# A change to a kernel

A Trainium2 kernel in raw Bass. Each change is traced through the code before it is run; then its result is given, and at the end why.

## The inputs

From the reference program:

~~~python
D_MODEL = 1024
BATCH = 1
SEQ = 256
DEPTH = 2
GRID_W = 64
CTX_LEN = 256
CHUNK = 64
GLA_HEADS = 4
GLA_DK = 64
GLA_DV = 128
GLA_GATE_RANK = 16
GLA_GATE_TAU = 16.0
ATT_Q_HEADS = 8
ATT_KV_HEADS = 2
ATT_HEAD_DIM = 64
ATT_GROUP = ATT_Q_HEADS // ATT_KV_HEADS
ROPE_AXIS_DIM = ATT_HEAD_DIM // 2
ROPE_THETA = 10000.0
Q_BLOCK = 128
HGRN_HEADS = 8
HGRN_DF = 128
HGRN_DV = D_MODEL // HGRN_HEADS
D_FF = ((8 * D_MODEL + 3 * 256 - 1) // (3 * 256)) * 256
EVEN_SIZES = (GLA_HEADS * GLA_DK, GLA_HEADS * GLA_DK, GLA_HEADS * GLA_DV, GLA_HEADS * GLA_DV, 2 * GLA_GATE_RANK,
              ATT_Q_HEADS * ATT_HEAD_DIM, ATT_KV_HEADS * ATT_HEAD_DIM, ATT_KV_HEADS * ATT_HEAD_DIM)
ODD_SIZES = (HGRN_HEADS * HGRN_DF,) * 3 + (HGRN_HEADS * HGRN_DV,) * 2
EVEN_MIX = GLA_HEADS * GLA_DV + ATT_Q_HEADS * ATT_HEAD_DIM
ODD_MIX = HGRN_HEADS * HGRN_DV
N_EVEN = (DEPTH + 1) // 2
N_ODD = DEPTH // 2
EPS = 1e-6
ADA_CHUNKS = 6
H_A = 8
Q_LORA = 256
KV_LORA = 128
NOPE_DIM = 64
def setup_inputs(seed=0):
    out = dict(first_inputs(seed))
    for name, value in second_inputs(seed + 1).items():
        if name != "x":
            out[name + "_2"] = value
    return out
def setup_inputs(seed=0):
    import zlib
    import numpy as np
    out = dict(_drawn_inputs(seed))
    spreads = {}
    factors = {'norm_post_mix': 3.748,
     'norm_pre_ffn': 3.39,
     'norm_post_ffn': 4.23,
     'gla_b_gate': 8.0,
     'gla_out_norm': 5.585,
     'att_q_norm': 8.0,
     'att_k_norm': 8.0,
     'hgrn_lower_bounds': 8.0,
     'hgrn_out_norm': 6.597,
     'norm1_g_2': 8.0,
     'norm2_g_2': 6.705,
     'mla_q_norm_g_2': 8.0,
     'mla_w_uq_2': 4.082,
     'mla_kv_norm_g_2': 8.0,
     'mla_qn_g_2': 8.0,
     'mla_kn_g_2': 8.0,
     's5_a_re_f_2': 64.0,
     's5_a_im_f_2': 59.496,
     's5_b_re_f_2': 64.0,
     's5_b_im_f_2': 64.0,
     's5_c_re_f_2': 64.0,
     's5_c_im_f_2': 64.0,
     's5_log_dt_f_2': 64.0,
     's5_a_re_b_2': 64.0,
     's5_a_im_b_2': 59.832,
     's5_b_re_b_2': 64.0,
     's5_b_im_b_2': 64.0,
     's5_c_re_b_2': 64.0,
     's5_c_im_b_2': 64.0,
     's5_log_dt_b_2': 64.0}
    for name, (base, spread) in spreads.items():
        noise = np.random.default_rng([zlib.crc32(name.encode()), seed]).standard_normal(out[name].shape)
        drawn = base * np.exp(spread * noise) if base else spread * noise
        out[name] = jnp.asarray(drawn.astype(out[name].dtype))
    for name, factor in factors.items():
        out[name] = (out[name] * factor).astype(out[name].dtype)
    return out
~~~

## The kernel

This version passes the check below. Parts that the changes do not touch are left out, as marked.

~~~python
from contextlib import ExitStack
import itertools
import math
import numpy as np
import concourse.bass as bass
from concourse import mybir
F32 = mybir.dt.float32
F32R = mybir.dt.float32r
U8 = mybir.dt.uint8
ALU = mybir.AluOpType
ACT = mybir.ActivationFunctionType
AX = mybir.AxisListType
D = 1024
KT = 8
T = 512
TC = 256
# ... lines 17 to 59 left out
    def then_inc(self, sem, step):
        return self
# ... lines 62 to 80 left out
    def __init__(self, p, name, e, core=None, stage="start"):
        self.p, self.E, self.name, self.e, self.stage = p, p.E, name, e, stage
        self.core = {"seen": {}, "table": None, "turn": {}, "free": {}, "frees": {}} if core is None else core
        self.kind = stage.split(".")[-1]
        self.own = None
    def on(self, stage):
        return type(self)(self.p, self.name, self.e, self.core, stage)
    def sig(self, *key, bank=None):
        name = f"{self.kind}_{self.name}"
        n = self.E.up(name, (self.stage,) + key if key else None, 1)
        self.own = (name, n)
        if self.E.counting:
            self.E.ends[self.stage, self.name] = (name, n)
        if bank is not None:
            self.E.bank[(self.stage,) + key] = bank
        return self.E.sem(name), 1
    def wait_ge(self, *key, of=None):
        key = (of or self.stage,) + key if key else None
        if key is None:
            if self.own is not None:
                self._wait(*self.own)
            return None
        if key in self.E.at or not self.E.counting:
            self._wait(*self.E.at[key])
        return self.p.ps[self.E.bank[key]] if key in self.E.bank else None
# ... lines 106 to 117 left out
class Pe(Engine):
# ... lines 119 to 130 left out
    def take(self, lo=0, hi=8):
        i = lo + self.core["turn"].get((lo, hi), 0) % (hi - lo)
        self.core["turn"][lo, hi] = self.core["turn"].get((lo, hi), 0) + 1
# ... lines 134 to 141 left out
class Vec(Engine):
    def tt(self, out, a, b, op):
        return BLANK if self.e is None else self.e.tensor_tensor(out, a, b, op)
    def mul(self, out, a, b):
        return self.tt(out, a, b, ALU.mult)
# ... lines 147 to 150 left out
    def ts(self, out, a, s1, op0, s2=None, op1=None):
        if self.e is None:
            return BLANK
        return self.e.tensor_scalar(out, a, s1, None, op0) if op1 is None else self.e.tensor_scalar(out, a, s1, s2, op0, op1)
    def stt(self, out, a, s, b, op0, op1):
        return BLANK if self.e is None else self.e.scalar_tensor_tensor(out=out, in0=a, scalar=s, in1=b, op0=op0, op1=op1)
# ... lines 157 to 162 left out
    def rmax(self, out, a):
        return BLANK if self.e is None else self.e.reduce_max(out, a, AX.X)
    def scan(self, out, a, b, op=ALU.add):
        return BLANK if self.e is None else self.e.tensor_tensor_scan(out, a, b, 0.0, ALU.mult, op)
    def keep(self, out, mask, data):
        return BLANK if self.e is None else self.e.copy_predicated(out, mask, data)
class Act(Engine):
# ... lines 170 to 175 left out
    def act(self, out, a, func, scale=1.0, bias=0.0, accum=None):
        self.table(func)
        if self.e is None:
            return BLANK
        if accum is None:
            return self.e.activation(out, a, func, bias=bias, scale=scale)
        return self.e.activation(out, a, func, bias=bias, scale=scale, accum_out=accum)
    def copy(self, out, a, scale=None):
        if self.e is None:
            return BLANK
        return self.e.activation(out, a, ACT.Copy) if scale is None else self.e.activation(out, a, ACT.Copy, scale=scale)
# ... lines 187 to 207 left out
class Program:
    def __init__(self, nc, ctx, io):
# ... lines 210 to 215 left out
        self.X = sb("X", [128, KT, T])
        self.H = sb("H", [128, KT, T])
# ... lines 218 to 220 left out
        self.RW = sb("RW", [128, 512])
        self.RS = sb("RS", [128, T])
# ... lines 223 to 228 left out
        with ExitStack() as st:
            a = lambda n, shape, dt=F32: st.enter_context(nc.sbuf_tensor("sb_" + n, shape, dt))
            self.HP = a("HP", [128, 2, KT, T], F32R)
# ... lines 232 to 236 left out
    def room(self, at, *shape):
        return shaped(self.R, at, self.NW, shape)
# ... lines 239 to 248 left out
    def hp(self, k, n):
        return self.HP[:, 0, k, 0:n], self.HP[:, 1, k, 0:n]
# ... lines 251 to 265 left out
class Place:
    def __init__(self, room, at=0, end=None):
        self.room, self.at, self.end = room, at, end
    def __call__(self, *shape):
        v = self.room(self.at, *shape)
# ... lines 271 to 273 left out
def halves(n0):
    return [(w, a, b) for w, a, b in ((1, 0, TC), (0, TC, T)) if b > n0]
class Start:
    name = "begin.start"
    def __init__(self, p):
        self.p = p
        self.e, self.r = p.room(0, 32), p.room(32, 32)
        a, _ = VEC["c"]
        self.src = p.vec[:, a:a + 32]
    def sp(self, sp):
# ... lines 284 to 286 left out
        sp.dma(p.X[:, :, :], io["xT"]).then_inc(*sp.full("full_x", "x"))
    def act(self, act):
        act = act.on(self.name)
        act.wait_ge("vec")
        act.act(self.e, self.src, ACT.Exp, scale=-1.0).then_inc(*act.sig("exp"))
    def dve(self, dve):
# ... lines 293 to 296 left out
        dve.ts(self.e, self.e, 1.0, ALU.add).then_inc(*dve.sig())
# ... lines 298 to 306 left out
class Mods:
    def __init__(self, p, n, W, bias, blk, l, pre, post, pre2, post2, pause, bufs, more_bufs=None, kn=2):
# ... lines 309 to 311 left out
        self.bias = VEC[bias][0] + 48 * l
# ... lines 313 to 331 left out
    def wait_co(self, e, j):
        e.wait_ge("co", of=self.name(self.rows[j][0]))
# ... lines 334 to 348 left out
    def turn_pe(self, pe, r):
        p, e = self.p, pe.on(self.name(r))
        e.wait_ge("copied")
        for m in range(4):
            i = e.mm(p.ps[7][:, 128 * m:128 * m + 128], p.RW[:, 128 * m:128 * m + 128], p.c("ident"), True, True)
# ... lines 354 to 365 left out
    def copy_act(self, act, r):
# ... lines 367 to 370 left out
        e.copy(p.RW[:, :], p.ps[7][:, :]).then_inc(*e.sig("copied"))
    def act(self, act, parts=(0, 1, 2)):
        for r in parts:
            for _ in range((self.nq - 1) * (1 + self.pause) + 1):
                yield
            self.copy_act(act, r)
            for _ in range(self.pause):
                yield
            yield
            yield
            yield
    def cols_dve(self, dve, r):
# ... lines 383 to 385 left out
        bb = p.vec[:, self.bias + 16 * r:self.bias + 16 * r + 16].rearrange("p (j m) -> p m j", j=4)
# ... lines 387 to 390 left out
        for j, (part, idx, name, one) in enumerate(self.rows):
            for w in range(2):
                m = M[:, 8 * idx:8 * idx + 8, w]
                if part != r:
                    continue
                if name is not None:
                    i = e.stt(self.CO[:, j, w, :], m, one, p.v(name, 8 * self.l, 8), ALU.add, ALU.mult)
# ... lines 398 to 405 left out
            yield
class Norm:
    def __init__(self, p, stage, n0, j, shift, mods, x=None, context=None, two=False):
        self.p, self.stage, self.n0, self.j, self.shift, self.mods = p, stage, n0, j, shift, mods
        self.x, self.bank = x, 6 if x is None else 0 if x[0] != "odd.res" else 3
        self.context, self.two = context, two
        self.s0 = n0 if context is None else TC
    def coeffs(self, t, w):
        return self.mods.CO[:, self.j, w, t:t + 1], self.mods.M[:, 8 * self.shift + t, w:w + 1]
    def pe(self, pe):
        p, a = self.p, self.s0
        pe.vacant(self.bank)
        for t in range(1, KT, 2) if self.two else range(KT):
            pe.wait_ge("two" if self.two else "sq", t)
            at = t - 1 if self.two else t
            i = pe.mm(p.ps[self.bank][:, 0:T - a], p.c("ones"), p.H[:, at, a:T], at == 0, t == KT - 1)
        i.then_inc(*pe.sig("sumsq"))
        pe.until(self.bank, "lnsum")
    def pool(self, pool):
        if self.two:
            for t in range(1, KT, 2):
                pool.wait_ge("sq", t)
                a, b = self.p.H[:, t - 1, self.n0:T], self.p.H[:, t, self.n0:T]
                pool.add(a, a, b).then_inc(*pool.sig("two", t))
    def context_act(self, act):
        p, act = self.p, act.on(self.stage)
        act.wait_ge(*self.context[1:], of=self.context[0])
        for t in range(KT):
            act.act(p.H[:, t, 0:TC], p.X[:, t, 0:TC], ACT.Square).then_inc(*act.sig("csq", t))
    def context_pe(self, pe, ps):
        pe = pe.on(self.stage)
        for t in range(KT):
            pe.wait_ge("csq", t)
            i = pe.mm(ps[:, TC:T], self.p.c("ones"), self.p.H[:, t, 0:TC], t == 0, t == KT - 1)
        i.then_inc(*pe.sig("csum"))
    def context_root(self, act, ps):
        p, act = self.p, act.on(self.stage)
        act.wait_ge("csum")
        act.act(p.RS[:, 0:TC], ps[:, TC:T], ACT.Ln, scale=1.0 / D, bias=p.eps()).then_inc(*act.sig("clnsum"))
        act.wait_ge("clnsum")
        act.act(p.RS[:, 0:TC], p.RS[:, 0:TC], ACT.Exp, scale=-0.5).then_inc(*act.sig("crstd"))
    def head_act(self, act, meanwhile=None):
        p, a, rs = self.p, self.s0, self.p.RS[:, self.s0 - self.n0:T - self.n0]
        for t in range(KT):
            if self.x is not None:
                act.wait_ge(*self.x[1:], t, of=self.x[0])
            act.act(p.H[:, t, a:T], p.X[:, t, a:T], ACT.Square).then_inc(*act.sig("sq", t))
# ... lines 453 to 455 left out
        act.act(rs, p.ps[self.bank][:, 0:T - a], ACT.Ln, scale=1.0 / D, bias=p.eps()).then_inc(*act.sig("lnsum"))
        act.wait_ge()
        act.act(rs, rs, ACT.Exp, scale=-0.5).then_inc(*act.sig("rstd"))
    def act_shift(self, act, t):
        p, n0 = self.p, self.n0
        act.wait_ge("xn", t)
        for w, a, b in halves(n0):
            sc, sh = self.coeffs(t, w)
            i = act.act(p.H[:, t, a:b], p.H[:, t, a:b], ACT.Identity, scale=sc, bias=sh)
# ... lines 465 to 476 left out
    def dve_one(self, dve, t):
        p, n0, n = self.p, self.n0, T - self.n0
        dve.mul(p.H[:, t, n0:T], p.X[:, t, n0:T], p.RS[:, 0:n]).then_inc(*dve.sig("xn", t))
    def dve_shift(self, dve, t):
        p, n0 = self.p, self.n0
        self.mods.wait_co(dve, self.j)
        dve.wait_ge("xn", t)
        for w, a, b in halves(n0):
            sc, sh = self.coeffs(t, w)
            i = dve.ts(p.H[:, t, a:b], p.H[:, t, a:b], sc, ALU.mult, sh, ALU.add)
# ... lines 487 to 490 left out
            self.dve_one(dve, t)
    def act_part(self, act, k):
        p, n0, n = self.p, self.n0, T - self.n0
        act.wait_ge("h", k)
# ... lines 495 to 500 stand in the diff
        self.head_act(act, lambda e: pieces.norm_act(e, 0))
# ... lines 502 to 516 stand in the diff
            if t:
                self.dve_part(dve, t - 1)
            if t == 2:
                pieces.norm_dve(dve, 1)
            if t == 4:
# ... lines 522 to 528 stand in the diff
        self.bank = 0 if down.banks is None else 4
        self.late = 6 if n0 == 0 else 8
        self.context = None
    def pe(self, pe):
        p, n, pe = self.p, T - self.n0, pe.on(self.name)
# ... lines 534 to 550 left out
    def gate_act(self, act, t):
# ... lines 552 to 555 left out
        for w, a, b in halves(self.n0):
# ... lines 557 to 559 left out
    def gate_dve(self, dve, t):
# ... lines 561 to 563 left out
        for w, a, b in halves(self.n0):
            a, b = a - self.n0, b - self.n0
            i = dve.ts(Y[:, t, a:b], y[:, a:b], self.mods.CO[:, self.j, w, t:t + 1], ALU.mult)
        i.then_inc(*dve.sig("gated", t))
    def act(self, act):
        p, n0, n, act = self.p, self.n0, T - self.n0, act.on(self.name)
        for t in range(KT):
            if self.down.add:
                act.wait_ge("y", t)
            else:
                act.wait_ge("sum", self.down.c, t, of=self.src)
            act.act(self.sq[:, t, 0:n], self.src_of(t), ACT.Square).then_inc(*act.sig("sq", t))
        for t in range(4, self.late):
            self.gate_act(act, t)
        act.wait_ge("sumsq")
        rs = p.RS[:, n0:T]
        act.act(rs, p.ps[self.bank][:, 0:n], ACT.Ln, scale=1.0 / D, bias=p.eps()).then_inc(*act.sig("lnsum"))
        act.wait_ge("lnsum")
        act.act(rs, rs, ACT.Exp, scale=-0.5).then_inc(*act.sig("rstd"))
        for t in range(self.late, KT):
            self.gate_act(act, t)
        if self.context is not None:
            self.context.context_root(act, p.ps[self.bank])
    def add_up(self, dve, t):
        n = T - self.n0
        first = [g[0] for g in self.groups if t in g][0]
        dve.wait_ge("sq", t)
        if first != t:
            if t - first > 1:
                dve.wait_ge("added", t - 1)
            dve.add(self.sq[:, first, 0:n], self.sq[:, first, 0:n], self.sq[:, t, 0:n]).then_inc(*dve.sig("added", t))
    def block(self, e, t):
        p, n0, Y = self.p, self.n0, self.down.Y
        e.wait_ge("rstd")
        e.wait_ge("gated", t)
        e.mul(Y[:, t, :], Y[:, t, :], p.RS[:, n0:T]).then_inc(*e.sig("yn", t))
        e.wait_ge("yn", t)
        e.add(p.X[:, t, n0:T], p.X[:, t, n0:T], Y[:, t, :]).then_inc(*e.sig("x", t))
    def dve(self, dve):
# ... lines 603 to 609 left out
                dve.add(Y[:, t, :], ps, Y[:, t, :]).then_inc(*dve.sig("y", t))
            if t >= 2:
                self.add_up(dve, t - 2)
        self.add_up(dve, KT - 2)
        self.add_up(dve, KT - 1)
# ... lines 615 to 625 stand in the diff
        self.begun = False
        self.slots = [n % 2 for n in range(len(loads))] if slots is None else slots
        for n, (size, _) in enumerate(loads):
            self.list += [(n, c, c + 1024 >= size) for c in range(0, size, 1024)]
        self.last = [max(x for x, piece in enumerate(self.list) if piece[0] == n) for n in range(len(loads))]
    def sp(self, sp, beside=None, first=0):
        for n in range(first, len(self.loads)):
# ... lines 633 to 715 left out
def tokens4_pe(p, pe, pieces, u):
    bs = []
    for k in range(KT):
# ... lines 719 to 724 left out
        for a in range(4):
# ... lines 726 to 728 left out
            i = pe.mm3(ps[:, :], [p.HP[:, z, k, 128 * a:128 * a + 128] for z in range(2)], [z[:, c:c + 512] for z in w], k == 0, k == KT - 1)
# ... lines 730 to 737 left out
def narrow_pe(p, pe, pieces, u, blocks):
    bs = []
    for k in range(KT):
# ... lines 741 to 745 left out
        for a, (kind, c0, m, at, _) in enumerate(blocks):
# ... lines 747 to 750 left out
            if kind == "tokens":
                i = pe.mm3(ps[:, 0:m], [p.HP[:, z, k, 128 * at:128 * at + 128] for z in range(2)], cut, k == 0, k == KT - 1)
# ... lines 753 to 762 left out
class Down:
    def __init__(self, p, c, kt, n, x, bufs, Y, add=False, last=False, resid=None, banks=None):
        self.p, self.c, self.kt, self.n, self.x, self.bufs, self.Y, self.add, self.last, self.resid = p, c, kt, n, x, bufs, Y, add, last, resid
# ... lines 766 to 770 left out
    def row_pe(self, pe, k, y, ts=tuple(range(KT))):
# ... lines 772 to 775 left out
        for t in ts:
            at, x, first = self.at(t), self.bufs[k % len(self.bufs)], k == 0
            if first and self.banks is None:
                pe.vacant(t)
            elif first and t % 2 == 0:
                pe.vacant(self.banks[t // 2])
                at, x = p.ps[self.banks[t // 2]], p.hp(k, T)
            i = pe.mm3(at, [z[:, 128 * t:128 * t + 128] for z in w], x, first and (self.banks is None or t % 2 == 0), last)
# ... lines 784 to 806 left out
    def act(self, act, ahead, ready):
        for k in range(3):
            self.act_part(act, k, ready)
        for k in range(self.kt):
            next(ahead)
            self.act_part(act, k + 3, ready)
        self.end_act(act)
    def end_act(self, act):
        if not self.last and not self.resid:
# ... lines 816 to 818 left out
    def dve_part(self, dve, k):
        if k < self.kt:
            hi, lo = self.bufs[k % len(self.bufs)]
            dve.wait_ge("xhi", self.c, k)
            dve.sub(lo, self.x(k), hi.bitcast(F32)).then_inc(*dve.sig("xp", self.c, k))
# ... lines 824 to 830 left out
    def end_dve(self, dve):
        p = self.p
        if self.resid:
            n0, j, mods = self.resid
            mods.wait_co(dve, j)
            for t in range(KT):
                ps = dve.wait_ge("sum", self.c, t)
                for w, a, b in halves(n0):
                    i = dve.stt(p.X[:, t, a:b], ps[:, a - n0:b - n0], mods.CO[:, j, w, t:t + 1], p.X[:, t, a:b], ALU.mult, ALU.add)
# ... lines 840 to 844 left out
class OutProj:
    def __init__(self, p, n, W, MIX, n0, norm, mods, order, ready, prior=None, free=None, banks=None):
        self.p, self.name, self.n0, self.ready = p, f"{n}.out", n0, ready
        nt = T - n0
        self.pieces = Pieces(p, self.name, out_loads(W, order))
        self.pieces.prior, self.pieces.free = prior, free
        self.down = Down(p, 0, KT, nt, lambda k: MIX[:, order[k], :], [p.hp(k, nt) for k in range(KT)], p.room2(0, KT, nt),
                         last=norm, resid=None if norm else (n0, 1, mods), banks=banks)
        self.resid = Resid(p, f"{n}.res", self.down, self.name, n0, 1, mods, p.H) if norm else None
# ... lines 854 to 867 left out
    def row_pe(self, pe, k):
        ts = tuple(range(KT)) if k or self.down.banks else (3, 4, 5, 0, 1, 2, 6, 7)
        self.down.row_pe(pe.on(self.name), k, k, ts)
    def pe(self, pe, k0=0):
        for k in range(k0, KT):
            self.row_pe(pe, k)
        if self.resid:
            self.resid.pe(pe)
    def act(self, act, x0, k0):
        for k in range(KT):
            self.some_act(act, [k] if k >= x0 else [], [k] if k >= k0 else [])
        self.down.end_act(act.on(self.name))
        if self.resid:
            self.resid.act(act)
    def dve(self, dve, x0, k0):
# ... lines 883 to 885 left out
        if self.resid:
            self.resid.dve(dve)
class Swiglu:
    def __init__(self, p, l, n0, x, mods, prep=None):
        self.p, self.name, self.x, self.n0, self.n, self.prep = p, f"ffn{l}.up", x, n0, T - n0, prep
# ... lines 891 to 895 left out
        if prep:
            prep.room(place(1024), place(768), place(512))
        Y = p.H[:, :, n0:T]
# ... lines 899 to 912 left out
        self.resid = Resid(p, f"ffn{l}.res", self.down, self.name, n0, 3, mods, self.G)
# ... lines 914 to 924 left out
    def pe(self, pe):
# ... lines 926 to 932 left out
        self.resid.pe(pe)
    def act(self, act):
        n, e = self.n, act.on(self.name)
        self.norm.flow_act(e, self.pieces)
        ahead = self.pieces.act_ahead(e)
        for c, (a, b) in enumerate(self.parts):
            for g in range(a // 2, b // 2):
                for _ in range(4):
                    next(ahead)
                for m in range(2):
                    ps = e.wait_ge("out", g, 2 * m)
                    if g:
                        e.wait_ge("taken", g - 1, 2 * m + 1)
                    e.act(self.tmp[m], ps[:, 0:n], ACT.Silu).then_inc(*e.sig("taken", g, 2 * m))
            if self.down.c == c:
                e.table(ACT.Ln)
                if self.resid.context is not None:
                    self.resid.context.context_act(act)
            self.downs[c].act(e, ahead, lambda e, k, a=a: e.wait_ge("taken", (a + k) // 2, 2 * (k % 2) + 1))
        self.resid.act(act)
    def dve(self, dve):
# ... lines 954 to 966 left out
                    ps = e.wait_ge("out", g, 2 * m + 1)
                    e.mul(self.G[:, 2 * g + m - a, :], ps[:, 0:n], self.tmp[m]).then_inc(*e.sig("taken", g, 2 * m + 1))
            self.downs[c].dve(e, ahead)
        if self.prep:
# ... lines 971 to 977 stand in the diff
        n, io = self.n, p.io
        self.cut = (0, 16, 32) if n0 == 0 else (0, 32)
        place = Place(p.room2)
        self.G = place(self.cut[1], n)
        if prep:
            prep.room(place(1024), place(768), p.RW[:, :])
# ... lines 984 to 992 left out
        self.downs = [Down(p, c, b - a, n, lambda k: self.G[:, k, :], [p.xp(i, n) for i in range(4)], None, resid=(n0, 3, mods))
# ... lines 994 to 1011 left out
    def act(self, act):
        n, e = self.n, act.on(self.name)
        self.norm.flow_act(e, self.pieces)
        ahead = self.pieces.act_ahead(e)
        for c, (a, b) in enumerate(self.parts):
            for g in range(a // 4, b // 4):
                for _ in range(4):
                    next(ahead)
                if c and g == a // 4:
                    e.wait_ge("xp", c - 1, self.downs[c - 1].kt - 1)
                for m in range(4):
                    ps = e.wait_ge("out", g, m)
                    e.act(self.G[:, 4 * g + m - a, :], ps[:, 0:n], ACT.Relu).then_inc(*e.sig("taken", g, m))
            self.downs[c].act(e, ahead, lambda e, k, a=a: e.wait_ge("squared", a + k))
# ... lines 1026 to 1038 left out
    def pool(self, pool):
        e = pool.on(self.name)
        self.norm.pool(e)
        for c, (a, b) in enumerate(self.parts):
            for f in range(a, b):
                x = self.G[:, f - a, :]
                e.wait_ge("taken", f // 4, f % 4)
                e.mul(x, x, x).then_inc(*e.sig("squared", f))
class Projections:
    FIRST = (0, 2, 4)
    def __init__(self, p, name, loads, mods, outs, x=None, context=None):
# ... lines 1050 to 1052 left out
    def sp(self, sp, first=0):
        self.pieces.sp(sp.on(self.name), None, first)
# ... lines 1055 to 1066 left out
    def act(self, e):
        if self.early:
            self.norm.mods.wait_co(e, self.norm.j)
            for t in range(KT):
                if t % 2 == 1:
                    self.norm.act_shift(e, t)
                if t in self.FIRST:
                    self.pieces.act_part(e, self.FIRST.index(t))
                self.norm.act_part(e, t)
        else:
            self.norm.flow_act(e, self.pieces)
        ahead = self.pieces.act_ahead(e)
        for u, (kind, outs) in enumerate(self.outs):
            for _ in range(4):
                next(ahead)
            for a, out in enumerate(outs):
                ps = e.wait_ge("out", u, a)
                if kind == "narrow":
                    rows, _, m, at, dst = out
                    i = e.copy(dst, ps[:, 0:m] if rows == "tokens" else ps[at:m, :])
                else:
                    dst, func, scale = out
                    i = e.act(dst, ps[:, :], func, scale=scale)
                i.then_inc(*e.sig("taken", u, a))
    def dve(self, e, beside=()):
# ... lines 1092 to 1106 left out
        for _ in beside:
            pass
class Levels:
    def __init__(self, p, tag, before, q, ks, F, c0, nc, scale, heads, bufs, lo, hi, ready):
        self.p, self.tag, self.before, self.q, self.ks, self.F, self.c0, self.nc = p, tag, before, q, ks, F, c0, nc
        self.scale, self.heads, self.bufs, self.lo, self.hi, self.ready = scale, heads, bufs, lo, hi, ready
        self.late = (hi - lo) >= 2 * len(heads)
        self.N = len(LEVELS)
    def diagonal_pe(self, pe):
        nc, c0, tag = self.nc, self.c0, self.tag
        self.ready(pe)
        for h, (pb, sz, P, dg) in enumerate(self.heads):
            b, ps = pe.take(self.lo, self.hi)
# ... lines 1120 to 1125 left out
    def products_pe(self, pe, m):
# ... lines 1127 to 1130 left out
        bs = [pe.take(self.lo, self.hi) for _ in self.heads]
# ... lines 1132 to 1150 left out
        act.act(E, E, ACT.Exp, scale=self.scale).then_inc(*act.sig("E", self.tag, n))
    def act(self, act):
        for n in range(self.N + 2):
            if n < self.N:
                self.decay_act(act, n)
            yield
# ... lines 1157 to 1171 left out
    def pool(self, pool):
        self.ready(pool)
        for n in range(self.N + 2):
            if 1 <= n <= self.N:
                self.keys_pool(pool, n - 1)
            yield
# ... lines 1178 to 1184 left out
    def diagonal(self, dve):
        nc, tag = self.nc, self.tag
        eye = self.p.c("ident").unsqueeze(1).broadcast_to([128, nc, 128])
        for h, (pb, sz, P, dg) in enumerate(self.heads):
# ... lines 1189 to 1192 left out
            dve.stt(P, S, 2.0 if len(dg) == 1 else 1.0, eye, ALU.mult, ALU.mult).then_inc(*dve.sig("P", tag, -1, h))
# ... lines 1194 to 1234 left out
class Across:
    def __init__(self, p, tag, before, q, ks, F, q0, nq, scale, W, Q, heads, chunks, lo, hi):
        self.p, self.tag, self.before, self.q, self.ks, self.F, self.q0, self.nq = p, tag, before, q, ks, F, q0, nq
        self.scale, self.W, self.Q, self.heads, self.chunks, self.lo, self.hi = scale, W, Q, heads, chunks, lo, hi
# ... lines 1239 to 1241 left out
    def keys_dve(self, dve):
# ... lines 1243 to 1247 left out
        for s in range(2):
# ... lines 1249 to 1257 left out
            for j, a, b in seq:
                if j == 2:
                    dve.wait_ge("X", self.tag, s, 0)
                dve.ts(x[:, j, :], a, e[:, b:b + 1], ALU.mult).then_inc(*dve.sig("X", self.tag, s, j))
# ... lines 1262 to 1281 left out
    def groups(self, h):
        pb, sz = self.heads[h][0:2]
        K = lambda s, j: self.W[s][pb:pb + sz, 128 * j:128 * j + 128]
        X = lambda s, j: self.W[2 + s][pb:pb + sz, j, :]
        pairs = {(0, 1): [(0, K(0, 0))], (1, 0): [(1, K(1, 1))], (2, 3): [(0, K(0, 2))], (3, 2): [(1, K(1, 3))],
                 (0, 2): [(0, X(0, 0)), (1, X(1, 1))], (1, 2): [(0, K(0, 1)), (1, X(1, 2))],
# ... lines 1288 to 1290 left out
    def scores_pe(self, pe, h):
        pb, sz = self.heads[h][0:2]
        for s in range(2):
            pe.wait_ge("Q", self.tag, s)
            pe.wait_ge("X", self.tag, s, 2)
# ... lines 1296 to 1312 left out
class Readout:
    def __init__(self, p, tag, og, gain, dst, n, tmp, lo, hi=None):
        self.p, self.tag, self.og, self.gain, self.dst, self.n, self.tmp, self.lo, self.hi = p, tag, og, gain, dst, n, tmp, lo, hi
# ... lines 1316 to 1322 left out
    def act(self, act, *key):
        self.square(act, *key)
        self.root(act)
# ... lines 1326 to 1328 left out
    def root(self, act):
        r = self.tmp[0]
        ps = act.wait_ge("osum", self.tag)
        act.act(r, ps[:, self.sums], ACT.Ln, scale=1.0 / 128, bias=self.p.eps()).then_inc(*act.sig("oln", self.tag))
        act.wait_ge()
        act.act(r, r, ACT.Exp, scale=-0.5).then_inc(*act.sig("or", self.tag))
    def dve(self, dve, *key):
# ... lines 1336 to 1339 left out
        dve.stt(self.dst, self.dst, self.gain, self.og, ALU.mult, ALU.mult).then_inc(*dve.sig("o", self.tag))
class RmsHeads:
    def __init__(self, p, tag, x, mat, K, n, dh, gain, tmp, lo, hi):
        self.p, self.tag, self.x, self.mat, self.K, self.n, self.dh, self.gain = p, tag, x, mat, K, n, dh, gain
        self.r, self.sq, self.lo, self.hi = tmp[0], tmp[1], lo, hi
# ... lines 1345 to 1352 left out
    def root(self, act):
        K = self.K
        ps = act.wait_ge("hsum", self.tag)
        act.act(self.r[0:K], ps[0:K, 0:self.n], ACT.Ln, scale=1.0 / self.dh, bias=self.p.eps(K)).then_inc(*act.sig("hln", self.tag))
        act.wait_ge("hln", self.tag)
        act.act(self.r[0:K], self.r[0:K], ACT.Exp, scale=-0.5).then_inc(*act.sig("hr", self.tag))
    def act(self, act):
        self.square(act)
        self.root(act)
    def dve(self, dve):
        dve.wait_ge("hr", self.tag)
        dve.stt(self.x, self.x, self.gain, self.r[0:self.K], ALU.mult, ALU.mult).then_inc(*dve.sig("hn", self.tag))
# ... lines 1365 to 1367 left out
        self.tmp, self.lo, self.hi = tmp, lo, hi
# ... lines 1369 to 1381 left out
class Attend:
    def __init__(self, p, tag, units, scale, st, sb, tb, vb):
        self.p, self.tag, self.units, self.scale, self.st = p, tag, units, scale, st
# ... lines 1385 to 1453 left out
    def maxima(self, dve, u):
# ... lines 1455 to 1460 left out
        dve.ts(m, m, -self.scale, ALU.mult).then_inc(*dve.sig("m", tag, u))
# ... lines 1462 to 1475 left out
class Even:
    LAG = 4
    def __init__(self, p, mods, next_mods, before, params):
        self.p, self.mods, self.more, self.before, self.params = p, mods, next_mods, before, params
        io = p.io
        W = io["even_w_in"][0]
        place = Place(p.room, 8192)
# ... lines 1483 to 1502 left out
        self.m = p.room(top, 7, 128)
        low = Place(p.room, 0, 8192)
# ... lines 1505 to 1510 left out
        place = Place(p.room, top)
# ... lines 1512 to 1514 left out
        room = p.slots[sa]
        self.PP = [p.slots[sp_][:, 2048 * h:2048 * h + 2048].rearrange("p (j x) -> p j x", j=4) for h in range(2)]
        self.levels, self.across, self.reads = [], [], []
        for m in range(2):
# ... lines 1519 to 1523 left out
            self.reads.append([Readout(p, (m, h), self.og[:, 2 * m + h, :], p.v("gla_n"), p.H[:, 2 * m + h, :], T, self.norms[h], 0, 3) for h in range(2)])
# ... lines 1525 to 1531 left out
        for m, c in itertools.product(range(4), range(4)):
# ... lines 1533 to 1535 left out
            units.append((heads, nk, m, c, p.H[:, 4 + m, :] if c == 3 else None))
        PP = [room[:, 1024 * i:1024 * i + 1024].rearrange("p (h n) -> p h n", h=2) for i in range(4)]
# ... lines 1538 to 1541 left out
        self.out = OutProj(p, "even", io["even_w_out"][0], p.H, 0, True, mods, order,
# ... lines 1543 to 1579 left out
    def gates_act(self, act, s):
        if s < 4:
# ... lines 1582 to 1586 left out
            act.act(Lt, ps[:, :], ACT.Identity, bias=self.p.v("gla_b", 2 * d + m)).then_inc(*act.sig("logit_taken", m, d))
# ... lines 1588 to 1592 left out
            act.act(aL, aL, ACT.Ln, bias=self.p.v("one")).then_inc(*act.sig("softplus", m, d))
# ... lines 1594 to 1648 left out
    def linear_dve(self, dve, s):
        for m in range(2):
# ... lines 1651 to 1658 left out
            if s == self.VALUES[m] + 2:
                for h in range(2):
# ... lines 1661 to 1664 left out
                    dve.stt(read.dst, read.dst, read.gain, read.og, ALU.mult, ALU.mult).then_inc(*dve.sig("o", read.tag))
# ... lines 1666 to 1721 left out
    def act(self, act):
        e = act.on("even.in")
        e.fence(*self.before)
        self.proj.act(e)
        act.fence("even.in")
        g, a, A = act.on("even.gla"), act.on("even.att"), self.attend
        for s in range(self.steps):
            t, t1, t2, n, n1 = self.unit(s), self.unit(s - 1), self.unit(s - 2), self.item(s), self.item(s - 1)
            mods, r, k = self.late_mods(s)
            if k == 3:
                mods.copy_act(act, r)
            if n is not None:
                self.square_act(a, n)
            if n1 is not None:
                self.root_act(a, n1)
            self.gates_act(g, s)
            if t is not None:
                A.exps(a, t)
            if t1 is not None:
                A.copies(a, t1)
            if t2 is not None:
                A.gather(a, t2)
            if self.halving(s):
                m, h = self.halving(s)
                self.levels[m].decay_act(g, h)
            self.linear_act(g, s)
            if s >= self.steps - 3:
                self.out.some_act(act, *self.EARLY[s - self.steps + 3])
        self.out.act(act, 3, 5)
# ... lines 1751 to 1786 left out
        self.out.dve(dve, 3, 5)
    def pool(self, pool):
        pool.on("even.in").fence(*self.before)
        pool.fence("even.in")
# ... lines 1791 to 1797 stand in the diff
        W = self.W = p.io["odd_w_in"][0]
        self.norm = Norm(p, "odd.in", 0, 0, 0, mods, ("ffn0.res", "x"))
        self.pieces = Pieces(p, "odd.in", [block_load(W, 3072), block_load(W, 3584)] + [self.head_load(h) for h in range(8)])
        self.V = p.H[:, :, :].rearrange("p h (j x) -> p h j x", j=4)
        place = Place(p.room, 8192, p.NW - 4096)
# ... lines 1803 to 1813 left out
        MIX = p.H[:, :, 0:TC]
# ... lines 1815 to 1847 left out
    def bounds_dve(self, e):
# ... lines 1849 to 1863 left out
        e.ts(p4[:, :, 1, :], p4[:, :, 1, :], 2.0 ** -60, ALU.max).then_inc(*e.sig("lb"))
    def project_pe(self, pe, h):
# ... lines 1866 to 1869 left out
        for k in range(KT):
# ... lines 1871 to 1873 left out
            x = [p.HP[:, z, k, :] for z in range(2)]
# ... lines 1875 to 1911 left out
    def out_dve(self, dve, h):
        if h == 6:
# ... lines 1914 to 1920 left out
            e.fill(self.p.HP[:, :, 0, TC:T].bitcast(F32)).then_inc(*e.sig("zeros"))
# ... lines 1922 to 1928 left out
        e, S = act.on("odd.proj"), self.sets[h % 2]
# ... lines 1930 to 1948 left out
    def project_dve(self, dve, ahead, h):
        p, e, S = self.p, dve.on("odd.proj"), self.sets[h % 2]
# ... lines 1951 to 1955 left out
        for d in range(2):
            p1, p0, g = self.pr[:, 2 * d + 1, h:h + 1], self.pr[:, 2 * d, h:h + 1], self.g[:, d, :]
            e.wait_ge("sf", h, d)
            e.ts(g, g, p0, ALU.mult, p1, ALU.add).then_inc(*e.sig("gate", h, d))
        yield
        for d in range(2):
            p0, k = self.pr[:, 2 * d, h:h + 1], S["k"][:, d, :]
            e.wait_ge("sb", h, d)
            e.ts(k, k, p0, ALU.mult).then_inc(*e.sig("k", h, d))
# ... lines 1965 to 2048 left out
    def act(self, act):
        e = act.on("odd.in")
        self.norm.flow_act(e, self.pieces)
        ahead = self.pieces.act_ahead(e)
        for u in range(2):
            for _ in range(4):
                next(ahead)
            for a in range(4):
                ps = e.wait_ge("out", u, a)
                e.copy(self.V[:, 4 * u:4 * u + 4, a, :], ps[:, :].rearrange("p (h x) -> p h x", h=4)).then_inc(*e.sig("taken", u, a))
        e.wait_ge("lbmax")
        e.act(self.ex, self.ex, ACT.Exp).then_inc(*e.sig("lbexp"))
        more = self.more.act(act)
        together(self.pieces_act(ahead), self.project_act(act, 0))
        for h in range(8):
            together(*([self.pieces_act(ahead)] if h < 7 else []), self.out_act(act, h), self.mix_act(act, h),
                     self.cross_act(act, h), self.read_act(act, h - 1), *([self.project_act(act, h + 1)] if h < 7 else []), steps(more, 11))
        together(self.read_act(act, 7), more)
        self.out.act(act, 10, 7)
# ... lines 2068 to 2077 left out
            together(self.levels[h].dve(dve.on("odd.mix")), self.cross_dve(dve, h), self.read_dve(dve, h - 1),
                     *([self.project_dve(dve, ahead, h + 1)] if h < 7 else []), self.out_dve(dve, h), steps(more, 11))
        together(self.read_dve(dve, 7), more)
        self.out.dve(dve, 10, 7)
    def pool(self, pool):
# ... lines 2083 to 2089 stand in the diff
        self.p, self.mods, self.more, self.before = p, mods, next_mods, before
        io = p.io
        W = io["w_in_2"][0]
        place = Place(p.room, 8192)
        self.rq, self.rk, self.rg, self.rv = (place(4, T) for _ in range(4))
        self.cq, self.ckv, self.kr = place(2, T), place(T), place(T)
        narrow = [(lambda s: s[:, :].rearrange("p (k n) -> p k n", k=KT)[:, :, 0:416], W[:, 0:416].rearrange("(k p) n -> p k n", p=128))]
        cp = lambda x, sc=1.0: [(x[:, m, :], ACT.Copy, sc) for m in range(4)]
# ... lines 2098 to 2105 left out
        low = Place(p.room, 0, 8192)
# ... lines 2107 to 2112 left out
        place = Place(p.room, top)
# ... lines 2114 to 2123 left out
        for m, c in itertools.product(range(4), range(4)):
# ... lines 2125 to 2127 left out
            units.append((heads, nk, m, c, p.H[:, m, :] if c == 3 else None))
# ... lines 2129 to 2132 left out
        self.F, self.Rv = p.H[:, 7, :], p.H[:, 3, :]
# ... lines 2134 to 2139 left out
        self.out = OutProj(p, "mla", io["w_out_2"][0], p.H, 0, False, mods, order,
# ... lines 2141 to 2152 left out
    def early_sp(self, sp):
        p, e = self.p, sp.on("mla.in")
        e.fence("0.prep", "odd.in", "odd.mix")
        e.dma(p.X[:, :, 0:TC], p.io["x2T"]).then_inc(*e.full("full_x", "x"))
# ... lines 2157 to 2179 left out
    def latents_act(self, e):
# ... lines 2181 to 2185 left out
        e.act(p.RS[:, :], ps[:, :], ACT.Ln, scale=1.0 / 256, bias=p.eps()).then_inc(*e.sig("cqln"))
        e.wait_ge("cqln")
        e.act(p.RS[:, :], p.RS[:, :], ACT.Exp, scale=-0.5).then_inc(*e.sig("cqr"))
        self.kvnorm.root(e)
    def latents_dve(self, e):
        p = self.p
        e.wait_ge("cqr")
        for m in range(2):
            e.stt(self.cq[:, m, :], self.cq[:, m, :], p.v("mq_n", m), p.RS[:, :], ALU.mult, ALU.mult).then_inc(*e.sig("cqn", m))
# ... lines 2195 to 2262 left out
        scores, values, centre, scale = self.blocks(s)
# ... lines 2264 to 2297 left out
    def retention_act(self, e, s):
        p = self.p
        y, w1, eq, num, den, lgm = (self.lg[:, j, :] for j in range(6))
        scores, values, centre, scale = self.blocks(s)
# ... lines 2302 to 2309 left out
        if scale is not None:
            ps = e.wait_ge("var", scale)
            e.act(self.r, ps[:, :], ACT.Ln, scale=1.0 / 64, bias=p.eps()).then_inc(*e.sig("varln", scale))
# ... lines 2313 to 2321 left out
    def gates_dve(self, e):
        y, w1, eq, num, den, lgm = (self.lg[:, j, :] for j in range(6))
        e.wait_ge("lgexp")
        e.ts(w1, y, -1.0, ALU.mult, 1.0, ALU.add).then_inc(*e.sig("w1"))
        e.wait_ge()
        e.ts(eq, w1, 1.0, ALU.is_equal).then_inc(*e.sig())
# ... lines 2328 to 2336 left out
        e.stt(lgm, num, -1.0, y, ALU.mult, ALU.mult).then_inc(*e.sig("lg"))
    def retention_dve(self, e, s):
# ... lines 2339 to 2341 left out
        scores, values, centre, scale = self.blocks(s)
        if centre is not None:
            ps = e.wait_ge("mu", centre)
            e.stt(self.o, ps[:, :], -1.0 / 64, self.o, ALU.mult, ALU.add).then_inc(*e.sig("centred", centre))
        if scale is not None:
# ... lines 2347 to 2349 left out
            e.mul(p.H[:, 4 + scale, :], self.o, self.rg[:, scale, :]).then_inc(*e.sig("mix", scale))
# ... lines 2351 to 2384 left out
        mods = self.more.pe(pe)
# ... lines 2386 to 2413 left out
    def act(self, act):
        e = act.on("mla.in")
        e.wait_ge("x")
        self.proj.act(e)
        act.fence("mla.in")
        e, r, A = act.on("mla.lat"), act.on("mla.ret"), self.attend
        mods = self.more.act(act)
        self.gates_act(r)
        self.latents_act(e)
        for s in range(self.steps):
            t, t1, t2, n, n1 = self.unit(s), self.unit(s - 1), self.unit(s - 2), self.item(s), self.item(s - 1)
            if n1 is not None:
                self.root_act(e, n1)
            if t1 is not None:
                A.copies(e, t1)
            if t2 == len(A.units) - 1:
                e.wait_ge("DJ", 7, of="mla.ret")
            if t2 is not None:
                A.gather(e, t2)
            if t is not None:
                A.exps(e, t)
            next(mods, None)
            if n is not None:
                self.make_act(e, n)
            self.retention_act(r, s)
            if s in (3, 4):
                self.values_act(e, (2 * s - 6, 2 * s - 5))
            if t is not None:
                next(mods, None)
            if s >= self.steps - 3:
                self.out.some_act(act, *self.EARLY[s - self.steps + 3])
        at_once(mods)
        self.out.act(act, 3, 6)
# ... lines 2447 to 2452 left out
        mods = self.more.dve(dve)
# ... lines 2454 to 2475 left out
    def pool(self, pool):
        pool.on("mla.in").fence(*self.before)
        pool.fence("mla.in")
        self.retention_pool(pool.on("mla.ret"))
# ... lines 2480 to 2495 left out
class S5Params:
# ... lines 2497 to 2523 left out
    def act(self, act):
        e = act.on("params.prep")
        e.wait_ge("ldt")
        e.act(self.dt, self.ldt[:, 2], ACT.Exp).then_inc(*e.sig("dt"))
        e.wait_ge("re")
        e.act(self.mag, self.re, ACT.Exp).then_inc(*e.sig("mag"))
        e.act(self.out[:, :, 512:544], self.re, ACT.Exp, scale=4.0).then_inc(*e.sig("r4"))
        e.wait_ge("th")
        e.act(self.s, self.th, ACT.Sin).then_inc(*e.sig("sin"))
        e.act(self.x, self.th, ACT.Abs).then_inc(*e.sig("abs"))
        e.wait_ge("quarter")
        e.act(self.c, self.x, ACT.Sin).then_inc(*e.sig("cos"))
    def dve(self, dve):
# ... lines 2537 to 2543 left out
        e.ts(k, th, float(np.float32(1 / (2 * math.pi))), ALU.mult).then_inc(*e.sig())
        for shift in (12582912.0, -12582912.0):
            e.wait_ge()
            e.ts(k, k, shift, ALU.add).then_inc(*e.sig())
        for part in (6.28125, 0.0019350051879882812, 3.0199159819e-07):
            e.wait_ge()
            e.stt(th, k, -part, th, ALU.mult, ALU.add).then_inc(*e.sig())
        e.wait_ge()
        e.ts(th, th, 3.1415925, ALU.min, -3.1415925, ALU.max).then_inc(*e.sig("th"))
# ... lines 2553 to 2559 left out
        e.ts(x, x, -1.0, ALU.mult, float(np.float32(math.pi / 2)), ALU.add).then_inc(*e.sig("quarter"))
# ... lines 2561 to 2566 left out
        e.ts(x, a1[0], -1.0, ALU.add).then_inc(*e.sig())
# ... lines 2568 to 2590 left out
    def tables(self, dve):
        p, e = self.p, dve.on("tables.prep")
        room = p.RS
# ... lines 2594 to 2612 left out
        e.fill(room[:, 0:1]).then_inc(*e.sig("done"))
# ... lines 2614 to 2620 left out
class S5Prepare:
# ... lines 2622 to 2627 left out
    def room(self, t, tab, small):
        self.t = [t[:, 512 * i:512 * i + 512] for i in range(2)]
        self.C, self.A = (x.rearrange("p (i q n) -> p i q n", i=2, q=16) for x in (tab[:, 0:512], tab[:, 512:768]))
        self.small = small
# ... lines 2632 to 2660 left out
    def store(self, e, fh, what, n):
# ... lines 2662 to 2668 left out
        e.wait_ge("block", fh, what)
# ... lines 2670 to 2738 left out
    def conjugate(self, e, out):
        im = self.src[:, 512:1024]
        e.wait_ge()
        e.ts(im, im, -1.0, ALU.mult).then_inc(*e.sig())
# ... lines 2743 to 2745 left out
class S5:
# ... lines 2747 to 2750 left out
        self.p, self.mods, self.before, self.params = p, mods, before, params
# ... lines 2752 to 2778 left out
    def glu_load(self, g):
        W = self.p.io["s5_w_glu_2"][0]
# ... lines 2781 to 2985 left out
    def skip_dve(self, e):
        for f in range(8):
            e.wait_ge("Y", f // 4, f % 4)
            e.wait_ge("h", f, of="s5.in")
            e.stt(self.Y[:, f, :], self.p.H[:, f, TC:T], self.p.v("s5d", f), self.Y[:, f, :], ALU.mult, ALU.add).then_inc(*e.sig("skip", f))
# ... lines 2991 to 3073 left out
    def glu_dve(self, e, k):
        e.wait_ge("ghi", k)
        hi, lo = self.gp(k)
        e.sub(lo, self.G[:, k, :], hi.bitcast(F32)).then_inc(*e.sig("gp", k))
    def dve(self, dve):
# ... lines 3079 to 3102 left out
        for g in range(4):
            for y in range(4 * g, 4 * g + 4):
                self.pieces.dve_part(e, y + 3)
            for x in (2 * g, 2 * g + 1):
# ... lines 3107 to 3110 left out
                X = p.X[:, x, TC:T]
                e.stt(X, self.O[:, x, :], self.mods.CO[:, 1, 0, x:x + 1], X, ALU.mult, ALU.add).then_inc(*e.sig("x", x))
        self.then.dve_first(dve)
    def pool(self, pool):
        self.norm.pool(pool.on("s5.in"))
        pool.on("s5.in").fence(*self.before)
class First:
    def __init__(self, p, mods, even, params):
        self.start, self.mods, self.norm, self.params = Start(p), mods, even.proj.norm, params
# ... lines 3120 to 3129 left out
    def act(self, act):
        self.start.act(act)
        self.params.act(act)
        act.on(Start.name).wait_ge("x")
        self.norm.head_act(act.on(self.norm.stage))
        together(self.mods.act(act, (0,)))
# ... lines 3136 to 3141 left out
    def pool(self, pool):
        pass
class Last:
    def __init__(self, p, before):
        self.p, self.before = p, before
    def sp(self, sp):
        e = sp.on("end.store")
        for a in range(0, KT, 2):
            e.wait_ge("y", 0, a + 1, of=self.before)
            e.dma(self.p.io["outX"][:, a:a + 2], self.p.X[:, a:a + 2, TC:T]).then_inc(*e.full("stored", "out", a))
# ... lines 3152 to 3275 left out
def program(nc, p):
    first = ("pre_mix", "post_mix", "pre_ffn", "post_ffn")
# ... lines 3278 to 3280 left out
    mods = [Mods(p, 0, "mod_w", "mod_b", 0, 0, *first, 0, (slot(2), slot(3), own(0), own(1)), (slot(0), slot(1))),
            Mods(p, 1, "mod_w", "mod_b", 0, 1, *first, 0, (slot(0), slot(1))),
            Mods(p, 2, "ada_w_2", "ada_b", 1, 0, *second, 5, (("_m", p.R[:, p.NW - 4096:p.NW]),)),
            Mods(p, 3, "ada_w_2", "ada_b", 1, 1, *second, 0, [(f"0{a}", p.slots[0][:, 2048 * i:2048 * i + 2048]) for i, a in enumerate("ab")], kn=1)]
# ... lines 3285 to 3298 left out
    for prior, pieces in ((even.out.pieces, ffn0.pieces), (ffn0.pieces, odd.pieces), (odd.out.pieces, ffn1.pieces),
                          (ffn1.pieces, mla.proj.pieces), (mla.out.pieces, mlp0.pieces), (s5.pieces, mlp1.pieces)):
        pieces.prior = prior
    s5.then, mlp1.pieces.begun = mlp1.pieces, True
    ffn1.resid.context = mla.proj.norm
# ... lines 3304 to 3343 left out
~~~

## The check

Each version is built for the chip and then run in the instruction-level simulator with its race detector on. The run must end, and the outputs must be finite and agree with the reference within bounds. A version can fail by a data race, a semaphore race, a deadlock, NaN or inf, wrong values, a read of memory that it has not written, or a refusal by the build. The simulator fills memory that was never written with NaN and refuses most reads of bytes that still belong to an earlier tile.

## Change 1, to the kernel above

~~~diff
--- before.py
+++ after.py
@@ -495,6 +495,7 @@
         act.copy(p.HP[:, 0, k, 0:n], p.H[:, k, n0:T]).then_inc(*act.sig("hi", k))
     def dve_part(self, dve, k):
         p, n0, n = self.p, self.n0, T - self.n0
+        dve.wait_ge("h", k)
         dve.wait_ge("hi", k)
         dve.sub(p.HP[:, 1, k, 0:n], p.H[:, k, n0:T], p.HP[:, 0, k, 0:n].bitcast(F32)).then_inc(*dve.sig("hp", k))
     def flow_act(self, act, pieces):
@@ -502,15 +503,32 @@
         pieces.norm_act(act, 1)
         self.mods.wait_co(act, self.j)
         for t in range(KT):
+            if t == 0:
+                act.wait_ge("xn", 0)
+                for w, a, b in halves(self.n0):
+                    sc, sh = self.coeffs(0, w)
+                    i = act.act(self.p.HP[:, 0, 0, a - self.n0:b - self.n0], self.p.RW[:, a - self.n0:b - self.n0], ACT.Identity, scale=sc, bias=sh)
+                i.then_inc(*act.sig("hi", 0))
+                continue
             if t % 2 == 1:
                 self.act_shift(act, t)
             self.act_part(act, t)
             if t == 1:
                 pieces.norm_act(act, 2)
     def flow_dve(self, dve, pieces):
+        p, n0 = self.p, self.n0
         pieces.norm_dve(dve, 0)
         self.dve_head(dve)
         for t in range(KT):
+            if t == 0:
+                dve.mul(p.RW[:, 0:T - n0], p.X[:, 0, n0:T], p.RS[:, 0:T - n0]).then_inc(*dve.sig("xn", 0))
+                self.mods.wait_co(dve, self.j)
+                dve.wait_ge("xn", 0)
+                for w, a, b in halves(n0):
+                    sc, sh = self.coeffs(0, w)
+                    i = dve.ts(p.H[:, 0, a:b], p.RW[:, a - n0:b - n0], sc, ALU.mult, sh, ALU.add)
+                i.then_inc(*dve.sig("h", 0))
+                continue
             self.dve_one(dve, t)
             if t % 2 == 0:
                 self.dve_shift(dve, t)
@@ -522,7 +540,6 @@
                 pieces.norm_dve(dve, 2)
         self.dve_part(dve, KT - 1)
 class Resid:
-    POOL = (2, 5)
     def __init__(self, p, name, down, src, n0, j, mods, sq):
         self.p, self.name, self.down, self.src, self.n0, self.j, self.mods, self.sq = p, name, down, src, n0, j, mods, sq
         self.groups = ((0, 1), (2, 3), (4, 5), (6, 7)) if down.add else ((0, 1, 2, 3, 4, 5), (6, 7))
@@ -615,11 +632,7 @@
         for t in range(gate, 4):
             self.gate_dve(dve, t)
         for t in range(KT):
-            if t not in self.POOL:
-                self.block(dve, t)
-    def pool(self, pool):
-        for t in self.POOL:
-            self.block(pool.on(self.name), t)
+            self.block(dve, t)
 class Pieces:
     def __init__(self, p, name, loads, slots=None):
         self.p, self.name, self.loads, self.list, self.prior, self.free = p, name, loads, [], None, None
@@ -971,7 +984,7 @@
             self.prep.dve(None)
         self.resid.dve(dve)
     def pool(self, pool):
-        self.resid.pool(pool)
+        pass
 class Squared:
     def __init__(self, p, l, n0, x, mods, prep=None):
         self.p, self.name, self.x, self.n0, self.n, self.prep = p, f"mlp{l}.up", x, n0, T - n0, prep
@@ -1791,7 +1804,6 @@
         g = pool.on("even.gla")
         for s in range(self.steps):
             self.linear_pool(g, s)
-        self.out.resid.pool(pool)
 class Odd:
     def __init__(self, p, mods, next_mods, before):
         self.p, self.mods, self.more, self.before = p, mods, next_mods, before
@@ -2083,7 +2095,6 @@
         pool.on("odd.in").fence(*self.before)
         for h in range(8):
             together(self.levels[h].pool(pool.on("odd.mix")), self.cross_pool(pool, h))
-        self.out.resid.pool(pool)
 class Mla:
     LAG = 5
     def __init__(self, p, mods, next_mods, before):
~~~

### Trace

1. The diff in order.
   - `dve_part` gains `dve.wait_ge("h", k)`.
   - `flow_act`, t = 0: waits "xn" 0, applies Identity with scale and bias from `RW` into `HP[:, 0, 0]`, signals "hi" 0, continues.
   - `flow_dve`, t = 0: the product `X*RS` goes to `RW`, signalling "xn" 0. After `wait_co` and "xn" 0, `ts` from `RW` writes `H[:, 0]`, signalling "h" 0.
   - `Resid.POOL` and `Resid.pool` go; all eight blocks run on DVE.
   - Swiglu's pool becomes `pass`; the Even and Odd calls to `resid.pool` go.

2. New wait in `dve_part`: does every k have an "h", on every path? `act_part` already has `act.wait_ge("h", k)`, and the early branch of `Projections.act` calls `act_part` for all t, so the key existed for every k. In the flow path, k = 0 is now signalled by the new `ts`. Even tiles go through `dve_shift`, and odd tiles through `act_shift`, which waits "xn" t from DVE. For k = 1, DVE issues `dve_one(1)`, then `dve_part(0)`; ACT can shift tile 1 from "xn" 1 alone. At t = 2 DVE issues `dve_one(2)` and `dve_shift(2)`, then `dve_part(1)` waits "h" 1 and "hi" 1, both ACT work needing only "xn" 1. For the last, `dve_part(7)` needs ACT's tile 7 from "xn" 7, already issued. No cycle appears.

3. First trip of the new flow, n0 = 0. DVE writes `RW[:, 0:512]`, the full declared width `[128, 512]`. `halves(0)` gives (1, 0, 256) and (0, 256, 512); ACT writes `HP[:, 0, 0, 0:256]` then `256:512`, and the signal rides on the second. Is the first half covered by a signal on the last instruction? The same form stands in `dve_shift`, and the Trainium skill's PSUM page calls the ScalarE and VectorE queues strict FIFO; the increment fires with the later instruction of that queue. For n0 = 256, `halves` gives only (0, 256, 512); indices `a - n0` are 0:256 in `RW` and `HP`, and 256:512 in `H`. These agree with `hp(k, n)`.

4. Operands. ACT reads fp32 SBUF and writes SBUF float32r, as `act.copy(p.HP[...])` wrote it. Scale and bias are `[128, 1]` columns, the same ones `act_shift` uses. DVE `ts` has one SBUF tensor input at partition 0. Everything starts at partition 0, so no quadrant question arises.

5. Values. Is hi + lo still the shifted tile? hi comes from ACT's affine, H from DVE's. `dve_part` computes lo = H − hi from the actual hi, so a rounding difference between engines falls into lo. The sum follows H.

6. `H[:, 0]` holds squares read by the PE sum. The new `ts` writes it after `RS` was needed by the multiply, and `RS` is written after "sumsq" through "lnsum" and "rstd". The old code's `dve_one(0)` wrote `H` at an even earlier point. With `two`, Pool's adds precede that sum via "two". Ordered.

7. `HP[:, 0, 0]` against earlier readers: the old copy followed "h" 0, the new one "xn" 0, slightly earlier on DVE. Between the two lie only `wait_co`, which ACT performs itself before the loop, and the DVE shift of `H`. Nothing that guards older `HP` readers is lost.

8. `RW` against Mods. `copy_act` writes `RW`, `turn_pe` reads it after "copied". Could the new DVE write meet a PE read in flight? Even drives `late_mods` within its steps; Odd drains `more` in `together(self.read_act(act, 7), more)` and the matching DVE line; Mla has `at_once(mods)` on ACT. DVE's `cols_dve` consumes the transposed bank 7, so DVE's later instructions follow that PE read; its own wait line is left out, but it must follow the matmul whose result it reads. First, where mods and a norm overlap, feeds the early branch, which does not touch `RW`.

9. `RW` the other way: a later `copy_act` overwrites `RW` after DVE's `ts` read it. ACT no longer waits "h" 0. But at t = 1 `act_shift` waits "xn" 1, which `sig` numbers after "h" 0 on the same stage-and-engine semaphore, so reaching that count covers the `ts`. Between norms, DVE's next write to `RW` follows ACT's read because `dve_part(0)` waits "hi" 0.

10. `RW` against the preparation: Squared with prep gives `prep.room(place(1024), place(768), p.RW[:, :])`, so `small` is `RW` in the same stage whose norm now uses it. If DVE alone fills `small` after the flow, the waits for "h" 0 and "hi" 0 close it. If a DMA fills it during the norm, it would collide. The lines that use `small` (2632 to 2738) and Squared's DVE body are left out; the printed `self.prep.dve(None)` in Swiglu sits at the end, after the flow. The question stays open on unseen lines.

11. Resid blocks on DVE. Block 2 and 5 wait "rstd", "gated" and their own "yn", the waits Pool performed. "gated" for late tiles comes from ACT after "rstd", with no dependence on DVE's blocks. Consumers wait "x" by key (`act.wait_ge(*self.x[1:], t, of=self.x[0])`), now resolved to a DVE count. The `RS` columns that the blocks read are rewritten by the next norm only after all squares, hence all "x" and "yn". Closed.

12. Removed Pool calls: did Pool's later work lean on them? Pool's next entries carry their own waits: `fence(*self.before)`, `wait_ge("sq", t)`, `wait_ge("taken", ...)`. `POOL` is used nowhere else in the printed lines.

13. Weighing: no printed line yields a certain fault. The riskiest new access is the DVE write and ACT read of `RW`; Mods is closed by "xn" 1, "hi" 0 and DVE's column step. The remaining doubt is the preparation's `small`, where a race would be the first failure. The forecast is a pass.

Verdict before the run: it passes the check (chance of passing: 66 in 100).

### Result

The version failed with a data race.

~~~text
RaceCondition: Single-core race (core 0)
WRITE(sb_RW) without proper synchronization with prior op WRITE(sb_RW) that updates full_small to 64, but this WRITE only waited on full_small >= 48. The prior op is SDMA packets on HWDGE queue of SP (qSPDynamicHW) engines 0,1,2,3,4,5,6,7,8,9,10,11,12,13,14,15 (#238 on engine 0).
Prior Instruction I-473 :  SP DMACopy wait:S[full_slot1]>=1152 out=[dt.float32@sb_RW_set:[[512, 128], [1, 512]]] in=[dt.float32@s5_small_set+69632:[[544, 128], [1, 512]]] queue=qSPDynamicHW mode=Copy oob_is_err=True cce_op=AluOpType.bypass single_packet=False ant_dge_precooked=True  update:S[full_small]+=16
Current Instruction I-21409 : DVE TensorTensor wait:S[up_act]>=279 out=[dt.float32@sb_RW_set:[[512, 128], [1, 512]]] in=[dt.float32@sb_X_set:[[4096, 128], [1, 512]], dt.float32@sb_RS_set:[[512, 128], [1, 512]]] op=AluOpType.mult  update:S[up_dve]++1
~~~

## Trying a fix

Step 10 found it: `small` is `RW`. SP's DMA I-473 into `sb_RW` raises full_small to 64; DVE's I-21409, having waited only for 48, overwrites it. Tile 0 needs scratch outside `RW`: `HP[:, 1, 0]`, unused until `dve_part(0)` waits for both readers.

~~~diff
--- before.py
+++ after.py
@@ -508,5 +508,5 @@
                 for w, a, b in halves(self.n0):
                     sc, sh = self.coeffs(0, w)
-                    i = act.act(self.p.HP[:, 0, 0, a - self.n0:b - self.n0], self.p.RW[:, a - self.n0:b - self.n0], ACT.Identity, scale=sc, bias=sh)
+                    i = act.act(self.p.HP[:, 0, 0, a - self.n0:b - self.n0], self.p.HP[:, 1, 0, a - self.n0:b - self.n0].bitcast(F32), ACT.Identity, scale=sc, bias=sh)
                 i.then_inc(*act.sig("hi", 0))
                 continue
@@ -522,10 +522,10 @@
         for t in range(KT):
             if t == 0:
-                dve.mul(p.RW[:, 0:T - n0], p.X[:, 0, n0:T], p.RS[:, 0:T - n0]).then_inc(*dve.sig("xn", 0))
+                dve.mul(p.HP[:, 1, 0, 0:T - n0].bitcast(F32), p.X[:, 0, n0:T], p.RS[:, 0:T - n0]).then_inc(*dve.sig("xn", 0))
                 self.mods.wait_co(dve, self.j)
                 dve.wait_ge("xn", 0)
                 for w, a, b in halves(n0):
                     sc, sh = self.coeffs(0, w)
-                    i = dve.ts(p.H[:, 0, a:b], p.RW[:, a - n0:b - n0], sc, ALU.mult, sh, ALU.add)
+                    i = dve.ts(p.H[:, 0, a:b], p.HP[:, 1, 0, a - n0:b - n0].bitcast(F32), sc, ALU.mult, sh, ALU.add)
                 i.then_inc(*dve.sig("h", 0))
                 continue
~~~

The norm no longer touches `RW`, so the prefetched `small` survives. `dve_part(0)` overwrites the scratch after "h" 0 and "hi" 0, which cover both readers. Earlier PE reads of `HP` precede "sumsq" in queue order, and DVE starts after "rstd". The new risk is an unseen use of `HP[:, 1, 0]` between the sum and `dve_part(0)`, or a fault in the moved residual blocks that this race hid. A pass is likely. Chance of passing: 84 in 100.

The patched version was refused by the build.

~~~text
DOES NOT COMPILE: [INTERNAL_ERROR] [NCC_INLA001] Unhandled exception with message: === BIR verification failed ===
Reason: Instruction output is consumed by FP32r matmult I-4559 but is not rounded to FP32r
Instruction: I-18946
Opcode: TensorTensor
Instruction Source: (TensorTensor: I-18946)Source Kernel "kernel:"File "kernel.py",line 144
Output index: 0
Argument AP:
Access Pattern: [[8192,128],[1,512]]
Offset: 4096
Memory Location: {sb_HP}@SB<0,106400>(128x32768)#Internal DebugInfo: <sb_HP||[128, 2, 8, 512]>
[cut]
~~~

### A second try, on top of the first

The first patch fell short: the build refused it before any run, so the race cure was not tested. The message, cut after its first frames, names TensorTensor I-18946 at offset 4096 in `sb_HP`. One half of `HP` holds KT * T = 8 * 512 = 4096 elements, so this is `HP[:, 1, 0]`, the patched `dve.mul` with `.bitcast(F32)`. Matmult I-4559 consumes that place as FP32r, and its writers must round. Rounding the product would lose bits that `H[:, 0]` needs. The scratch must be plain F32, outside `RW`. `H[:, 7]` serves: its square is spent once "sumsq" has led to "rstd", and `dve_one(7)` refills it only after `dve_part(0)` has waited for "h" 0 and "hi" 0.

~~~diff
--- before.py
+++ after.py
@@ -508,5 +508,5 @@
                 for w, a, b in halves(self.n0):
                     sc, sh = self.coeffs(0, w)
-                    i = act.act(self.p.HP[:, 0, 0, a - self.n0:b - self.n0], self.p.HP[:, 1, 0, a - self.n0:b - self.n0].bitcast(F32), ACT.Identity, scale=sc, bias=sh)
+                    i = act.act(self.p.HP[:, 0, 0, a - self.n0:b - self.n0], self.p.H[:, KT - 1, a:b], ACT.Identity, scale=sc, bias=sh)
                 i.then_inc(*act.sig("hi", 0))
                 continue
@@ -522,10 +522,10 @@
         for t in range(KT):
             if t == 0:
-                dve.mul(p.HP[:, 1, 0, 0:T - n0].bitcast(F32), p.X[:, 0, n0:T], p.RS[:, 0:T - n0]).then_inc(*dve.sig("xn", 0))
+                dve.mul(p.H[:, KT - 1, n0:T], p.X[:, 0, n0:T], p.RS[:, 0:T - n0]).then_inc(*dve.sig("xn", 0))
                 self.mods.wait_co(dve, self.j)
                 dve.wait_ge("xn", 0)
                 for w, a, b in halves(n0):
                     sc, sh = self.coeffs(0, w)
-                    i = dve.ts(p.H[:, 0, a:b], p.HP[:, 1, 0, a - n0:b - n0].bitcast(F32), sc, ALU.mult, sh, ALU.add)
+                    i = dve.ts(p.H[:, 0, a:b], p.H[:, KT - 1, a:b], sc, ALU.mult, sh, ALU.add)
                 i.then_inc(*dve.sig("h", 0))
                 continue
~~~

`H` is F32 and `dve_one(7)` already writes the same columns, so the rounding refusal should go and `RW` stays untouched. PE and Pool have finished with the squares by "rstd", and "hi" 0 covers ACT's read before tile 7 is formed. What remains is an unseen reader of `H[:, 7]` early in a norm, or a fault hidden in the moved residual blocks. Both look less likely than a pass. Chance of passing: 86 in 100.

The patched version passed the check.

The pass confirms that tile 0's product can wait in `H[:, 7]`; the patched version was not run on a chip. It cures the fault, adds no wait and keeps the early "hi" 0 and the all-DVE `Resid`. Try 2's "its writers must round" is too wide: `e.fill(self.p.HP[:, :, 0, TC:T].bitcast(F32))` built in the passing kernel. That DVE starts after "rstd" rests on the left-out body of `dve_head`.

## Why change 1 failed

A buffer lent to a prefetch belongs to it from the transfer's start to its last reader, and a foreign write, with the reads of what it wrote, has to be ordered wholly before the transfer or wholly after that last reader. The message reports that the write has no order against the transfer. Before the change the norm kept tile 0 in `H` and did not touch `RW`. The Trainium skill's DMA page agrees that only the full semaphore count means the data has landed.

On a chip. The product can overwrite the table, or the table can land between the multiply and its readers. Not run.

The refused build adds a second rule: a multiply result written into a buffer that an FP32r matmult consumes has to be rounded to FP32r, and writing it through an F32 view does not count as rounding.

The trace in hindsight. Step 10 found the place and let it go. It wrote "If a DMA fills it during the norm, it would collide", then ended with "The question stays open on unseen lines". Step 13 nevertheless forecast a pass.

Step 10 named the case that would have closed it, DVE alone filling `small` after the flow, but no printed line showed that case. The printed lines showed no guard against a DMA: the diff adds no wait on any `full_` semaphore before the multiply, and no wait on SP's side either, so a loader written before the change had no reason to respect the norm's new use of `RW`. A load that lands early is no safer, since the multiply then destroys the table.

Step 8 dealt with `Mods` alone. Step 13 named the right access, the DVE write of `RW`, and the right first failure, a race on the preparation's `small`; its forecast was the error. Step 11's finding on the moved `Resid` blocks held, since the patched version keeps them on DVE and passes.

To carry over. When a change borrows an existing buffer as scratch, list every alias handed out by a constructor call such as `prep.room(..., p.RW[:, :])`, and require one of two orders: a wait for that owner's DMA count and last read before the first borrowed write, or a wait before the owner's load for the last borrowed access. When moving the scratch instead, check the new place's dtype rules as well as its lifetime.
